# One transformer-style layer: RG-LRU and gated linear attention mixer, then squared-ReLU FFN

A Trainium2 kernel in Tile, and a series of changes to it. Each change is traced through the code, then its result is given.

The weights stream through one list of items: `issue_dma` loads a block into `raw`, `issue_split` cuts it into an F32R high part on ACT and a low part on DVE, and the item's `mm` runs three matmuls per product on PE. The items compute v, then q, k, the RG-LRU inputs and gates, the output projection and the FFN, with PSUM tiles tagged `b0` to `b7` holding one bank each. Work that follows a projection, such as the transposes for `lrT` and the steps of the linear attention, is put in `queues`, and `pop()` emits one step of each queue at the end of every item. `tc.manual_schedule()` keeps each engine's instructions in the order of the code, and Tile adds the waits for data and for slots. `raw`, `whi` and `wlo` have three slots each; the PSUM tags and the `p1` tags have one.

## The inputs

The reference program's inputs, by name, type and shape:

~~~text
x_prompt: float32 [1, 256, 2048]
x_sample: float32 [1, 256, 2048]
norm_mix_pre: float32 [1, 2048]
w_in: float32 [1, 2048, 5152]
rg_conv_w: float32 [1, 4, 1024]
rg_conv_b: float32 [1, 1024]
rg_a_w_fwd: float32 [1, 4, 256, 256]
rg_a_b_fwd: float32 [1, 1024]
rg_i_w_fwd: float32 [1, 4, 256, 256]
rg_i_b_fwd: float32 [1, 1024]
rg_lambda_fwd: float32 [1, 1024]
rg_a_w_bwd: float32 [1, 4, 256, 256]
rg_a_b_bwd: float32 [1, 1024]
rg_i_w_bwd: float32 [1, 4, 256, 256]
rg_i_b_bwd: float32 [1, 1024]
rg_lambda_bwd: float32 [1, 1024]
gla_gk_w_fwd: float32 [1, 16, 512]
gla_gk_b_fwd: float32 [1, 512]
gla_gk_w_bwd: float32 [1, 16, 512]
gla_gk_b_bwd: float32 [1, 512]
gla_norm: float32 [1, 256]
w_out: float32 [1, 2048, 2048]
norm_mix_post: float32 [1, 2048]
norm_ffn_pre: float32 [1, 2048]
w_up: float32 [1, 2048, 8192]
w_down: float32 [1, 8192, 2048]
norm_ffn_post: float32 [1, 2048]
~~~

## The kernel

This version passes the check below.

~~~python
from collections import deque
from contextlib import ExitStack
import concourse.bass as bass
import concourse.tile as tile
from concourse import mybir
from concourse._compat import with_exitstack
from concourse.masks import make_identity
F32 = mybir.dt.float32
F32R = mybir.dt.float32r
I32 = mybir.dt.int32
AF = mybir.ActivationFunctionType
ALU = mybir.AluOpType
PSUM = bass.MemoryType.PSUM
DRAM = bass.MemoryType.DRAM
P = 128
D = 2048
KD = D // P
TOK = 512
SEQ = 256
NT = TOK // P
H = 4
DK = 128
DV = 256
CH = 64
RANK = 16
FF = 4 * D
NG = 8
GF = FF // P // NG
EPS = 1e-6
VC = 352
C_CONVW = 0
C_CONVB = 32
C_AF, C_IF, C_AB, C_IB = 40, 48, 56, 64
C_LAM = 72
C_GKF, C_GKB = 88, 92
C_GN = 96
NVEC = 98
class Item:
    def __init__(self, src, n, mm, pre=None, post=None):
        self.src, self.n, self.mm, self.pre, self.post = src, n, mm, pre, post
@with_exitstack
def hymba_kernel(ctx: ExitStack, tc: tile.TileContext, x, wz, wv, wg, wo, wu, wd, vec, gkw, nw, out):
    nc = tc.nc
    act, dve, pe, pool = nc.scalar, nc.vector, nc.tensor, nc.gpsimd
    const = ctx.enter_context(tc.tile_pool(name="const", bufs=1))
    ring = ctx.enter_context(tc.tile_pool(name="ring", bufs=3))
    actp = ctx.enter_context(tc.tile_pool(name="actp", bufs=1))
    mrp = ctx.enter_context(tc.tile_pool(name="mrp", bufs=1))
    psp = ctx.enter_context(tc.tile_pool(name="psp", bufs=1, space=PSUM))
    drp = ctx.enter_context(tc.tile_pool(name="drp", bufs=1, space=DRAM))
    ctx.enter_context(tc.manual_schedule())
    def bank(i):
        return psp.tile([P, 512], F32, tag=f"b{i}", name=f"b{i}")
    items = []
    raws, splits = {}, {}
    state = {"dma": 0, "split": 0}
    def issue_dma(upto):
        while state["dma"] <= upto and state["dma"] < len(items):
            i = state["dma"]
            r = ring.tile([P, 1024], F32, tag="raw", name="raw")
            nc.sync.dma_start(out=r[:, :items[i].n], in_=items[i].src)
            raws[i] = r
            state["dma"] += 1
    def issue_split(upto):
        while state["split"] <= upto and state["split"] < len(items):
            i = state["split"]
            n = items[i].n
            r = raws.pop(i)
            hi = ring.tile([P, 1024], F32R, tag="whi", name="whi")
            lo = ring.tile([P, 1024], F32R, tag="wlo", name="wlo")
            act.copy(hi[:, :n], r[:, :n])
            dve.tensor_tensor(out=lo[:, :n], in0=r[:, :n], in1=hi[:, :n].bitcast(F32), op=ALU.subtract)
            splits[i] = (hi, lo)
            state["split"] += 1
    queues = [deque(), deque()]
    def pop():
        for q in queues:
            if q:
                q.popleft()()
    vecs = const.tile([P, NVEC], F32, name="vecs")
    gkw_sb = const.tile([48, 512], F32, name="gkw_sb")
    ident = const.tile([P, P], F32, name="ident")
    ones = const.tile([P, P], F32, name="ones")
    maskf = const.tile([P, P], I32, name="maskf")
    maskb = const.tile([P, P], I32, name="maskb")
    smask = const.tile([P, 520], F32, name="smask")
    nsp = const.tile([P, 32], F32, name="nsp")
    lrT = const.tile([48, TOK], F32, name="lrT")
    stat = const.tile([P, 48], F32, name="stat")
    half = const.tile([P, 1], F32, name="half")
    mr = mrp.tile([P, KD, TOK], F32, tag="mr", name="mr")
    def mr_row(t):
        return mr[:, 4 * t:4 * t + 4, :].rearrange("p a b -> p (a b)")
    for t in range(NT):
        nc.sync.dma_start(out=mr_row(t), in_=x[t * P:(t + 1) * P, :])
    actH = actp.tile([P, KD, TOK], F32R, tag="actH", name="actH")
    actL = actp.tile([P, KD, TOK], F32R, tag="actL", name="actL")
    def rstd_of(dst, src, n):
        pool.tensor_scalar(out=dst, in0=src, scalar1=1.0 / n, scalar2=EPS, op0=ALU.mult, op1=ALU.add)
        pool.tensor_tensor(out=dst, in0=dst, in1=half, op=ALU.pow)
    def split_T(h, t, j, b):
        ps = bank(b)
        for i in range(4):
            k = 4 * j + i
            pe.transpose(out=ps[:, i * P:(i + 1) * P], in_=h[:, k * P:(k + 1) * P], identity=ident)
        v = ps.rearrange("p (a b) -> p a b", b=P)
        hi = actH[:, 4 * j:4 * j + 4, t * P:(t + 1) * P]
        lo = actL[:, 4 * j:4 * j + 4, t * P:(t + 1) * P]
        act.copy(hi, v)
        dve.tensor_tensor(out=lo, in0=v, in1=hi.bitcast(F32), op=ALU.subtract)
    p1 = {}
    vs = {}
    def triple(ps, a, b, first, last):
        (ah, al), (bh, bl) = a, b
        pe.matmul(ps, lhsT=ah, rhs=bh, start=first, stop=False)
        pe.matmul(ps, lhsT=ah, rhs=bl, start=False, stop=False)
        pe.matmul(ps, lhsT=al, rhs=bh, start=False, stop=last)
    def v_mm(c, kp):
        def mm(hi, lo):
            if kp == 0:
                p1["vps"] = [bank(4 * (c % 2) + t) for t in range(NT)]
            for t in range(NT):
                ps = p1["vps"][t]
                for kk in range(2):
                    k = 2 * kp + kk
                    sl = slice(t * P, (t + 1) * P)
                    triple(ps[:, :VC], (actH[:, k, sl], actL[:, k, sl]),
                           (hi[:, kk * VC:(kk + 1) * VC], lo[:, kk * VC:(kk + 1) * VC]),
                           kp == 0 and kk == 0, kp == 7 and kk == 1)
        return mm
    def v_post(c):
        def post():
            v = p1["v"]
            for t in range(NT):
                ps = p1["vps"][t]
                if c == 0:
                    dve.tensor_copy(p1["lr"][:, t, :], ps[:, 0:48])
                    act.copy(v[:, t, 0:16], ps[:, 16:32])
                    act.copy(v[:, t, 16:VC - 32], ps[:, 48:VC])
                else:
                    o = c * VC - 32
                    (act.copy if t % 2 else dve.tensor_copy)(v[:, t, o:o + VC], ps[:, :VC])
            if c == 0:
                queues[0].append(lr_transpose)
                queues[0].append(lr_evac)
        return post
    def lr_transpose():
        p1["lrps"] = bank(4)
        for t in range(NT):
            pe.transpose(out=p1["lrps"][:48, t * P:(t + 1) * P], in_=p1["lr"][:, t, :], identity=ident)
    def lr_evac():
        act.copy(lrT, p1["lrps"][:48, :])
    for c in range(3):
        for kp in range(8):
            items.append(Item(wv[c, kp], 2 * VC, v_mm(c, kp), None, v_post(c) if kp == 7 else None))
    items[0].pre = lambda: open_p1()
    rot = {"n": 0}
    MAINB = [0, 1, 6, 7]
    def main_bank():
        b = bank(MAINB[rot["n"] % 4])
        rot["n"] += 1
        return b
    def zT_items(f, evac):
        st = {}
        def mk(hf):
            def mm(hi, lo):
                if hf == 0:
                    st["ps"] = main_bank()
                for kk in range(8):
                    k = 8 * hf + kk
                    sl = slice(kk * P, (kk + 1) * P)
                    triple(st["ps"], (hi[:, sl], lo[:, sl]), (actH[:, k, :], actL[:, k, :]), k == 0, k == 15)
            return mm
        items.append(Item(wz[f, 0], 1024, mk(0)))
        items.append(Item(wz[f, 1], 1024, mk(1), None, lambda: evac(st["ps"])))
    def wk(tag, dt=F32, shape=(P, TOK)):
        return p1["pool"].tile(list(shape), dt, tag=tag, name=tag)
    gd = {}
    def q_evac(h):
        def f(ps):
            q = wk("q")
            act.activation(q, ps, AF.Copy, scale=DK ** -0.5)
            gd["q", h] = q
        return f
    def k_evac(h):
        def f(ps):
            k = wk("k")
            dve.tensor_copy(k, ps)
            gd["k", h] = k
            steps = gla_steps(h)
            overlap(steps)
        return f
    def overlap(steps):
        pend = list(queues[0])
        keep = max(len(pend) - 2, 0)
        tail = pend[keep:]
        merged = []
        for n, step in enumerate(steps):
            if n < len(tail):
                merged.append(lambda a=tail[n], b=step: (a(), b()))
            else:
                merged.append(step)
        queues[0].clear()
        queues[0].extend(pend[:keep] + merged)
    def rev(t, lo, hi):
        return t[:, lo:hi][:, ::-1]
    def gla_steps(h):
        s = {}
        mA = mr[:, 8 + 2 * h, :]
        mB = mr[:, 9 + 2 * h, :]
        hv = slice(h * DV, (h + 1) * DV)
        v = p1["v"]
        def lg(d, b):
            ps = bank(b)
            pe.matmul(ps, lhsT=gkw_sb[32 * d:32 * d + RANK, h * DK:(h + 1) * DK],
                      rhs=lrT[32 * d:32 * d + RANK, :], start=True, stop=True)
            s["lg", d] = ps
        def decays(d):
            ps = s["lg", d]
            bias = vecs[:, (C_GKF, C_GKB)[d] + h:(C_GKF, C_GKB)[d] + h + 1]
            t1, t2, t3 = wk("t1"), wk("t2"), wk("t3")
            act.activation(t2, ps, AF.Abs, bias=bias)
            act.activation(t2, t2, AF.Exp, scale=-1.0)
            act.activation(t2, t2, AF.Ln, bias=1.0)
            dve.tensor_scalar(out=t1, in0=ps, scalar1=bias, scalar2=0.0, op0=ALU.add, op1=ALU.min)
            dve.tensor_tensor(out=t1, in0=t1, in1=t2, op=ALU.subtract)
            if d == 0:
                dve.tensor_tensor_scan(out=t3, data0=smask[:, 0:TOK], data1=t1, initial=0.0,
                                       op0=ALU.mult, op1=ALU.add)
            else:
                dve.tensor_tensor_scan(out=rev(t3, 0, TOK), data0=rev(smask, 1, TOK + 1), data1=rev(t1, 0, TOK),
                                       initial=0.0, op0=ALU.mult, op1=ALU.add)
            c3 = t3.rearrange("p (c i) -> p c i", i=CH)
            last = c3[:, :, CH - 1:CH] if d == 0 else c3[:, :, 0:1]
            dve.tensor_tensor(out=t2.rearrange("p (c i) -> p c i", i=CH), in0=last.to_broadcast([P, 8, CH]),
                              in1=c3, op=ALU.subtract)
            qe, ke, ks = wk(f"qe{d}"), wk(f"ke{d}"), wk(f"ks{d}")
            dec = p1["dec"].tile([P, 8], F32, tag=f"dec{d}", name=f"dec{d}")
            act.activation(qe, t3, AF.Exp, scale=1.0 / 16)
            act.activation(ke, t3, AF.Exp, scale=-1.0 / 16)
            act.activation(ks, t2, AF.Exp, scale=1.0 / 16)
            act.activation(dec, last.rearrange("p a b -> p (a b)"), AF.Exp, scale=1.0 / 16)
            q, k = gd["q", h], gd["k", h]
            dve.tensor_tensor(out=qe, in0=qe, in1=q, op=ALU.mult)
            dve.tensor_tensor(out=ke, in0=ke, in1=k, op=ALU.mult)
            dve.tensor_tensor(out=ks, in0=ks, in1=k, op=ALU.mult)
            s["qe", d], s["ke", d], s["ks", d], s["dec", d] = qe, ke, ks, dec
        def attn(d, b):
            ps = bank(b)
            for t in range(NT):
                sl = slice(t * P, (t + 1) * P)
                pe.matmul(ps[:, sl], lhsT=s["ke", d][:, sl], rhs=s["qe", d][:, sl], start=True, stop=True)
            s["at", d] = ps
        def select(d):
            dst = (mA, mB)[d]
            pool.memset(dst, 0.0)
            m = (maskf, maskb)[d]
            for t in range(NT):
                sl = slice(t * P, (t + 1) * P)
                dve.copy_predicated(out=dst[:, sl], mask=m, data=s["at", d][:, sl])
            if d == 1:
                dve.tensor_tensor(out=mA, in0=mA, in1=mB, op=ALU.add)
        def ksT(d, b):
            ps = bank(b)
            for t in range(NT):
                sl = slice(t * P, (t + 1) * P)
                pe.transpose(out=ps[:, sl], in_=s["ks", d][:, sl], identity=ident)
            s["ktps", d] = ps
        def ksT_evac(d):
            kt = wk(f"ke{d}")
            act.copy(kt, s["ktps", d])
            s["kt", d] = kt
        def kv(d, c, b):
            ps = bank(b)
            r0 = (c % 2) * CH
            for sq in range(2):
                t = 2 * sq + c // 2
                pe.matmul(ps[:, sq * DV:(sq + 1) * DV], lhsT=s["kt", d][r0:r0 + CH, t * P:(t + 1) * P],
                          rhs=v[r0:r0 + CH, t, hv], start=True, stop=True)
            s["kv", d, c] = ps
        order = {0: [0, 1, 2], 1: [3, 2, 1]}
        home = {(0, 0): "ks0", (0, 1): "t1", (0, 2): "t2", (1, 0): "ks1", (1, 1): "t3", (1, 2): None}
        def state_up(d, n):
            c = order[d][n]
            nxt = c + 1 if d == 0 else c - 1
            tg = home[d, n]
            S = mB if tg is None else wk(tg)
            ps = s["kv", d, c]
            if n == 0:
                dve.tensor_copy(S, ps)
            else:
                prev = s["S", d, c]
                for sq in range(2):
                    sl = slice(sq * DV, (sq + 1) * DV)
                    dve.scalar_tensor_tensor(out=S[:, sl], in0=prev[:, sl],
                                             scalar=s["dec", d][:, 4 * sq + c:4 * sq + c + 1],
                                             in1=ps[:, sl], op0=ALU.mult, op1=ALU.add)
            s["S", d, nxt] = S
        def o_intra(m, b):
            ps = bank(b)
            s["o", m] = ps
            vv = slice(h * DV + m * P, h * DV + (m + 1) * P)
            for t in range(NT):
                sl = slice(t * P, (t + 1) * P)
                pe.matmul(ps[:, sl], lhsT=v[:, t, vv], rhs=mA[:, sl], start=(t == 0), stop=False)
        def o_inter(d, m):
            ps = s["o", m]
            cs = (1, 2, 3) if d == 0 else (0, 1, 2)
            for c in cs:
                for sq in range(2):
                    o = sq * DV + m * P
                    sl = slice(sq * SEQ + c * CH, sq * SEQ + (c + 1) * CH)
                    pe.matmul(ps[:, sl], lhsT=s["S", d, c][:, o:o + P], rhs=s["qe", d][:, sl],
                              start=False, stop=(d == 1 and c == cs[-1] and sq == 1))
        def s0():
            lg(0, 2)
            lg(1, 3)
        def s1():
            decays(0)
        def s2():
            decays(1)
            attn(0, 4)
            ksT(0, 5)
        def s3():
            select(0)
            ksT_evac(0)
            attn(1, 2)
            ksT(1, 3)
        def s4():
            select(1)
            ksT_evac(1)
            kv(0, 0, 4)
            kv(0, 1, 5)
        def s5():
            state_up(0, 0)
            state_up(0, 1)
            kv(0, 2, 2)
            kv(1, 3, 3)
        def s6():
            state_up(0, 2)
            state_up(1, 0)
            kv(1, 2, 4)
            kv(1, 1, 5)
        def s7():
            state_up(1, 1)
            state_up(1, 2)
            for m in range(2):
                o_intra(m, 2 + m)
                o_inter(0, m)
        def s8():
            for m in range(2):
                o_inter(1, m)
        def s9():
            for m in range(2):
                dst = (mA, mB)[m]
                act.copy(dst, s["o", m])
                sq = wk(f"ke{m}")
                act.activation(sq, s["o", m], AF.Square)
                s["sq", m] = sq
        def s10():
            ps = bank(4)
            for m in range(2):
                pe.matmul(ps, lhsT=ones, rhs=s["sq", m], start=(m == 0), stop=(m == 1))
            s["ss"] = ps
        def s11():
            r = wk("rs")
            act.activation(r, s["ss"], AF.Ln, scale=1.0 / DV, bias=stat[:, 47:48])
            act.activation(r, r, AF.Exp, scale=-0.5)
            for m in range(2):
                dst = (mA, mB)[m]
                dve.scalar_tensor_tensor(out=dst, in0=dst, scalar=vecs[:, C_GN + m:C_GN + m + 1], in1=r,
                                         op0=ALU.mult, op1=ALU.mult)
            gd["done", h] = True
        return [s0, s1, s2, s3, s4, s5, s6, s7, s8, s9, s10, s11]
    rg = {}
    def rx_evac(ft):
        n, m = divmod(ft, 2)
        def f(ps):
            xp = p1["xp"]
            act.copy(xp[:, :, 2:2 + SEQ], ps.rearrange("p (s t) -> p s t", s=2))
            xc = wk(f"xc{m}")
            x3 = xc.rearrange("p (s t) -> p s t", s=2)
            dve.tensor_scalar(out=x3, in0=xp[:, :, 0:SEQ], scalar1=vecs[:, C_CONVW + ft:C_CONVW + ft + 1],
                              scalar2=vecs[:, C_CONVB + ft:C_CONVB + ft + 1], op0=ALU.mult, op1=ALU.add)
            for j in range(1, 4):
                c = C_CONVW + 8 * j + ft
                dve.scalar_tensor_tensor(out=x3, in0=xp[:, :, j:j + SEQ], scalar=vecs[:, c:c + 1], in1=x3,
                                         op0=ALU.mult, op1=ALU.add)
            if m == 0:
                rg["xch"] = wk("xch", F32R, (P, 2, TOK))
                rg["xcl"] = wk("xcl", F32R, (P, 2, TOK))
            act.copy(rg["xch"][:, m, :], xc)
            dve.tensor_tensor(out=rg["xcl"][:, m, :], in0=xc, in1=rg["xch"][:, m, :].bitcast(F32), op=ALU.subtract)
            rg["xc", m] = xc
        return f
    def gate_item(ft):
        n, m = divmod(ft, 2)
        s = {}
        cols = (C_AF, C_IF, C_AB, C_IB)
        def mm(hi, lo):
            for g in range(4):
                ps = main_bank()
                for kt in range(2):
                    sl = slice((2 * g + kt) * P, (2 * g + kt + 1) * P)
                    triple(ps, (hi[:, sl], lo[:, sl]), (rg["xch"][:, kt, :], rg["xcl"][:, kt, :]), kt == 0, kt == 1)
                s["ps", g] = ps
        def post():
            for g in range(4):
                o = wk(f"g{g}")
                act.activation(o, s["ps", g], AF.Sigmoid, bias=vecs[:, cols[g] + ft:cols[g] + ft + 1])
                s["g", g] = o
            s["T", 0], s["T", 1] = mr[:, ft, :], wk("T")
            for d in range(2):
                act.activation(s["T", d], s["g", 2 * d], AF.Tanh, scale=nsp[:, 16 + 8 * d + ft:17 + 8 * d + ft])
            queues[1].extend([r1, r2])
        def r1():
            for d in range(2):
                act.activation(s["g", 2 * d], s["g", 2 * d], AF.Exp, scale=nsp[:, 8 * d + ft:8 * d + ft + 1])
            for d in range(2):
                act.activation(s["T", d], s["T", d], AF.Sqrt)
            xc = rg["xc", m]
            for d in range(2):
                dve.tensor_tensor(out=s["g", 2 * d + 1], in0=s["g", 2 * d + 1], in1=xc, op=ALU.mult)
        def r2():
            for d in range(2):
                a, i, T = s["g", 2 * d], s["g", 2 * d + 1], s["T", d]
                dve.scalar_tensor_tensor(out=T, in0=a, scalar=1.0, in1=T, op0=ALU.add, op1=ALU.mult)
                dve.tensor_tensor(out=i, in0=i, in1=T, op=ALU.mult)
                for sq in range(2):
                    lo, hi = sq * SEQ, (sq + 1) * SEQ
                    w = (lambda t: t[:, lo:hi]) if d == 0 else (lambda t: rev(t, lo, hi))
                    dve.tensor_tensor_scan(out=w(T), data0=w(a), data1=w(i), initial=0.0, op0=ALU.mult, op1=ALU.add)
            dve.tensor_tensor(out=mr[:, ft, :], in0=s["T", 0], in1=s["T", 1], op=ALU.add)
            rg["done", ft] = True
        items.append(Item(wg[ft], 1024, mm, None, post))
    def g_evac(j):
        def f(ps):
            assert gd.get(("done", j // 2))
            t = wk("q")
            act.activation(t, ps, AF.Sigmoid)
            dve.tensor_tensor(out=t, in0=t, in1=ps, op=ALU.mult)
            dve.tensor_tensor(out=mr[:, 8 + j, :], in0=mr[:, 8 + j, :], in1=t, op=ALU.mult)
        return f
    def gate_evac(j):
        def f(ps):
            assert rg.get(("done", j))
            t, u = wk("k"), wk("q")
            act.activation(t, ps, AF.Square)
            dve.tensor_scalar(out=t, in0=t, scalar1=0.044715, scalar2=1.0, op0=ALU.mult, op1=ALU.add)
            dve.tensor_tensor(out=t, in0=t, in1=ps, op=ALU.mult)
            act.activation(u, t, AF.Tanh, scale=0.7978845608028654)
            dve.scalar_tensor_tensor(out=u, in0=u, scalar=1.0, in1=ps, op0=ALU.add, op1=ALU.mult)
            dve.scalar_tensor_tensor(out=mr[:, j, :], in0=mr[:, j, :], scalar=0.5, in1=u, op0=ALU.mult, op1=ALU.mult)
        return f
    for n in range(4):
        zT_items(n, q_evac(n))
        if n:
            gate_item(2 * n - 2)
        zT_items(4 + n, k_evac(n))
        if n:
            gate_item(2 * n - 1)
        zT_items(8 + 2 * n, rx_evac(2 * n))
        zT_items(9 + 2 * n, rx_evac(2 * n + 1))
    for j in range(8):
        zT_items(24 + j, g_evac(j))
        if j < 2:
            gate_item(6 + j)
    for j in range(8):
        zT_items(16 + j, gate_evac(j))
    def open_p1():
        st = ExitStack()
        p1["stack"] = st
        p1["pool"] = st.enter_context(tc.tile_pool(name="p1", bufs=1))
        p1["dec"] = st.enter_context(tc.tile_pool(name="decp", bufs=1))
        p1["v"] = wk("v", F32, (P, NT, H * DV))
        p1["lr"] = wk("lr", F32, (P, NT, 48))
        p1["xp"] = wk("xp", F32, (P, 2, SEQ + 3))
        pool.memset(p1["xp"][:, :, 0:2], 0.0)
        pool.memset(p1["xp"][:, :, SEQ + 2:SEQ + 3], 0.0)
    p2 = {}
    KPO = [4, 5, 6, 7, 0, 1, 2, 3]
    def mix_split(kp, s):
        sl = slice(s * 256, (s + 1) * 256)
        ks = slice(2 * kp, 2 * kp + 2)
        act.copy(actH[:, ks, sl], mr[:, ks, sl])
        dve.tensor_tensor(out=actL[:, ks, sl], in0=mr[:, ks, sl], in1=actH[:, ks, sl].bitcast(F32), op=ALU.subtract)
    def open_p2():
        while queues[0] or queues[1]:
            pop()
        p1["stack"].close()
        p2["f"] = ctx.enter_context(tc.tile_pool(name="fp", bufs=1))
        p2["pool"] = ctx.enter_context(tc.tile_pool(name="p2", bufs=2))
        p2["wpost"] = p2["f"].tile([P, D], F32, tag="wpost", name="wpost")
        nc.sync.dma_start(out=p2["wpost"], in_=nw[1:2, :].to_broadcast([P, D]))
    def g2_mm(s, c, j, kp):
        def mm(hi, lo):
            if j == 0:
                b0 = 2 * (c % 2)
                p2["ps"] = [bank(b0), bank(b0 + 1)]
            for i in range(2):
                t = 2 * s + i
                sl = slice(t * P, (t + 1) * P)
                for kk in range(2):
                    k = 2 * kp + kk
                    triple(p2["ps"][i], (actH[:, k, sl], actL[:, k, sl]),
                           (hi[:, kk * 512:(kk + 1) * 512], lo[:, kk * 512:(kk + 1) * 512]),
                           j == 0 and kk == 0, j == 7 and kk == 1)
        return mm
    def g2_pre(s, c, j):
        def pre():
            if s == 0 and c == 0:
                if j == 0:
                    open_p2()
                    mix_split(KPO[0], 0)
                if j < 7:
                    mix_split(KPO[j + 1], 0)
            if s == 0 and c == 1:
                mix_split(KPO[j], 1)
            if c == 0 and j == 0:
                p2["mw"] = [p2["pool"].tile([P, D], F32, tag=f"mw{i}", name=f"mw{i}", bufs=1) for i in range(2)]
            if s == 0 and c == 2 and j == 0:
                nc.sync.dma_start(out=mr_row(0), in_=x[0:P, :])
                nc.sync.dma_start(out=mr_row(1), in_=x[P:2 * P, :])
                nc.sync.dma_start(out=mr_row(3), in_=nw[2:3, :].to_broadcast([P, D]))
        return pre
    def g2_post(s, c):
        def post():
            for i in range(2):
                t = 2 * s + i
                ps = p2["ps"][i]
                sl = slice(c * 512, (c + 1) * 512)
                dve.tensor_tensor(out=p2["mw"][i][:, sl], in0=ps, in1=p2["wpost"][:, sl], op=ALU.mult)
                jk = p2["pool"].tile([P, 512], F32, tag="jk", name="jk")
                act.activation(jk, ps, AF.Square, accum_out=stat[:, 4 + 4 * t + c:5 + 4 * t + c])
                if c == 3:
                    queues[0].extend(tail_steps(t, p2["mw"][i]))
        return post
    x1d = drp.tile([TOK, D], F32, name="x1d")
    def tail_steps(t, mw):
        slot = mr_row(t % 2)
        rs = stat[:, 20 + t:21 + t]
        rs2 = stat[:, 24 + t:25 + t]
        def a():
            dve.tensor_reduce(out=rs, in_=stat[:, 4 + 4 * t:8 + 4 * t], axis=mybir.AxisListType.X, op=ALU.add)
            rstd_of(rs, rs, D)
            dve.scalar_tensor_tensor(out=mw, in0=mw, scalar=rs, in1=slot, op0=ALU.mult, op1=ALU.add)
            act.activation(slot, mw, AF.Square, accum_out=rs2)
            rstd_of(rs2, rs2, D)
        def b():
            nc.scalar.dma_start(out=x1d[t * P:(t + 1) * P, :], in_=mw)
            dve.scalar_tensor_tensor(out=slot, in0=mw, scalar=rs2, in1=mr_row(3), op0=ALU.mult, op1=ALU.mult)
        def c():
            split_T(slot, t, 0, 4)
            split_T(slot, t, 1, 5)
        def d():
            split_T(slot, t, 2, 6)
            split_T(slot, t, 3, 7)
            if t < 2:
                nc.scalar.dma_start(out=slot, in_=x[(t + 2) * P:(t + 3) * P, :])
        return [a, b, c, d]
    for s in range(2):
        for c in range(4):
            for j, kp in enumerate(KPO):
                items.append(Item(wo[c, kp], 1024, g2_mm(s, c, j, kp), g2_pre(s, c, j),
                                  g2_post(s, c) if j == 7 else None))
    def up_items(g, fi, banks, sl):
        st = {}
        w = sl.stop - sl.start
        ft = g * GF + fi
        def mk(hf):
            def mm(hi, lo):
                if g == 0 and fi == 0 and hf == 0 and sl.start == 0:
                    p2["fH"] = p2["f"].tile([P, GF, TOK], F32R, tag="fH", name="fH")
                    p2["fL"] = p2["f"].tile([P, GF, TOK], F32R, tag="fL", name="fL")
                if hf == 0:
                    st["ps"] = bank(banks[fi % len(banks)])
                for kk in range(8):
                    k = 8 * hf + kk
                    ws = slice(kk * P, (kk + 1) * P)
                    triple(st["ps"][:, :w], (hi[:, ws], lo[:, ws]), (actH[:, k, sl], actL[:, k, sl]), k == 0, k == 15)
            return mm
        def post():
            ps = st["ps"][:, :w]
            r = p2["pool"].tile([P, 512], F32, tag="jk", name="jk")
            f = p2["pool"].tile([P, 512], F32, tag="ft", name="ft")
            act.activation(r[:, :w], ps, AF.Relu)
            dve.scalar_tensor_tensor(out=f[:, :w], in0=ps, scalar=0.0, in1=r[:, :w], op0=ALU.max, op1=ALU.mult)
            act.copy(p2["fH"][:, fi, sl], f[:, :w])
            dve.tensor_tensor(out=p2["fL"][:, fi, sl], in0=f[:, :w], in1=p2["fH"][:, fi, sl].bitcast(F32),
                              op=ALU.subtract)
        items.append(Item(wu[ft, 0], 1024, mk(0)))
        items.append(Item(wu[ft, 1], 1024, mk(1), None, post))
    def down_items(g):
        last = g == NG - 1
        for c in range(4):
            st = {}
            for kp in range(4):
                def mm(hi, lo, c=c, kp=kp, st=st):
                    if kp == 0:
                        b0 = 4 if c % 2 == 0 else 0
                        st["ps"] = [bank(b0 + t) for t in range(NT)]
                    for t in range(NT):
                        sl = slice(t * P, (t + 1) * P)
                        for kk in range(2):
                            k = 2 * kp + kk
                            triple(st["ps"][t], (p2["fH"][:, k, sl], p2["fL"][:, k, sl]),
                                   (hi[:, kk * 512:(kk + 1) * 512], lo[:, kk * 512:(kk + 1) * 512]),
                                   k == 0, k == GF - 1)
                def post(c=c, st=st):
                    cs = slice(c * 512, (c + 1) * 512)
                    for t in range(NT):
                        y = p2["y"][:, t, cs]
                        if g == 0:
                            if t % 2:
                                act.copy(y, st["ps"][t])
                            else:
                                dve.tensor_copy(y, st["ps"][t])
                            continue
                        dve.tensor_tensor(out=y, in0=st["ps"][t], in1=y, op=ALU.add)
                        if last:
                            jk = p2["pool"].tile([P, 512], F32, tag="jk", name="jk")
                            act.activation(jk, y, AF.Square, accum_out=stat[:, 4 + 4 * t + c:5 + 4 * t + c])
                            dve.tensor_tensor(out=y, in0=y, in1=p2["wpost2"][:, cs], op=ALU.mult)
                    if last and c == 3:
                        for t in range(NT):
                            final(t)
                def pre(c=c, kp=kp):
                    if g == 0 and c == 0 and kp == 0:
                        while queues[0]:
                            pop()
                        p2["y"] = mrp.tile([P, NT, D], F32, tag="mr", name="y")
                        p2["wpost2"] = p2["f"].tile([P, D], F32, tag="wpost", name="wpost2")
                        nc.sync.dma_start(out=p2["wpost2"], in_=nw[3:4, :].to_broadcast([P, D]))
                    if last and c == 0 and kp == 0:
                        p2["x1"] = actp.tile([P, NT, D], F32, tag="actH", name="x1")
                        for t in range(NT):
                            nc.scalar.dma_start(out=p2["x1"][:, t, :], in_=x1d[t * P:(t + 1) * P, :])
                items.append(Item(wd[g, c, kp], 1024, mm, pre, post if kp == 3 else None))
    def final(t):
        rs = stat[:, 20 + t:21 + t]
        dve.tensor_reduce(out=rs, in_=stat[:, 4 + 4 * t:8 + 4 * t], axis=mybir.AxisListType.X, op=ALU.add)
        rstd_of(rs, rs, D)
        dve.scalar_tensor_tensor(out=p2["x1"][:, t, :], in0=p2["y"][:, t, :], scalar=rs, in1=p2["x1"][:, t, :],
                                 op0=ALU.mult, op1=ALU.add)
        (nc.sync, nc.scalar)[t % 2].dma_start(out=out[t * P:(t + 1) * P, :], in_=p2["x1"][:, t, :])
    for fi in range(GF):
        up_items(0, fi, [0, 1, 2, 3], slice(0, 256))
    for fi in range(GF):
        up_items(0, fi, [4, 5, 6, 7], slice(256, 512))
    for g in range(NG):
        if g:
            for fi in range(GF):
                up_items(g, fi, [4, 5, 6, 7], slice(0, TOK))
        down_items(g)
    make_identity(nc, ident)
    pool.memset(half, -0.5)
    p0s = ExitStack()
    p0 = p0s.enter_context(tc.tile_pool(name="p0", bufs=2))
    wpre = p0.tile([P, D], F32, name="wpre", bufs=1)
    nc.scalar.dma_start(out=wpre, in_=nw[0:1, :].to_broadcast([P, D]))
    nc.scalar.dma_start(out=vecs, in_=vec)
    nc.scalar.dma_start(out=gkw_sb, in_=gkw)
    issue_dma(2)
    for t in range(NT):
        hh = p0.tile([P, D], F32, tag="h", name="h")
        act.activation(hh, mr_row(t), AF.Square, accum_out=stat[:, t:t + 1])
        rstd_of(stat[:, t:t + 1], stat[:, t:t + 1], D)
        dve.scalar_tensor_tensor(out=hh, in0=mr_row(t), scalar=stat[:, t:t + 1], in1=wpre, op0=ALU.mult, op1=ALU.mult)
        for j in range(4):
            split_T(hh, t, j, (4 * t + j) % 8)
    pool.memset(ones, 1.0)
    pool.memset(stat[:, 47:48], EPS)
    pool.memset(smask, 1.0)
    pool.memset(smask[:, 0:512].rearrange("p (c i) -> p c i", i=CH)[:, :, 0:1], 0.0)
    pool.memset(smask[:, 512:513], 0.0)
    mt = p0.tile([P, 2, P], F32, name="mt", bufs=1)
    pool.affine_select(out=mt[:, 0, :], in_=ones, pattern=[[1, P]], compare_op=ALU.is_ge, fill=0.0, base=0,
                       channel_multiplier=-1)
    pool.affine_select(out=mt[:, 1, :], in_=ones, pattern=[[-1, P]], compare_op=ALU.is_ge, fill=0.0, base=0,
                       channel_multiplier=1)
    pool.memset(mt[0:CH, 0, CH:P], 0.0)
    pool.memset(mt[CH:P, 1, 0:CH], 0.0)
    dve.tensor_copy(maskf, mt[:, 0, :])
    dve.tensor_copy(maskb, mt[:, 1, :])
    lam = vecs[:, C_LAM:C_LAM + 16]
    e = p0.tile([P, 6, 16], F32, name="sp", bufs=1)
    act.activation(e[:, 0], lam, AF.Abs)
    act.activation(e[:, 0], e[:, 0], AF.Exp, scale=-1.0)
    dve.tensor_scalar(out=e[:, 1], in0=e[:, 0], scalar1=2.0, scalar2=None, op0=ALU.add)
    dve.reciprocal(out=e[:, 1], in_=e[:, 1])
    dve.tensor_tensor(out=e[:, 1], in0=e[:, 0], in1=e[:, 1], op=ALU.mult)
    dve.tensor_tensor(out=e[:, 2], in0=e[:, 1], in1=e[:, 1], op=ALU.mult)
    dve.memset(e[:, 3], 2.0 / 17)
    for k in range(15, 0, -2):
        dve.tensor_tensor(out=e[:, 3], in0=e[:, 3], in1=e[:, 2], op=ALU.mult)
        dve.tensor_scalar(out=e[:, 3], in0=e[:, 3], scalar1=2.0 / k, scalar2=None, op0=ALU.add)
    dve.tensor_tensor(out=e[:, 3], in0=e[:, 3], in1=e[:, 1], op=ALU.mult)
    dve.tensor_scalar(out=e[:, 4], in0=lam, scalar1=-1.0, scalar2=0.0, op0=ALU.mult, op1=ALU.max)
    dve.tensor_tensor(out=e[:, 3], in0=e[:, 3], in1=e[:, 4], op=ALU.add)
    dve.tensor_scalar(out=nsp[:, 0:16], in0=e[:, 3], scalar1=-8.0, scalar2=None, op0=ALU.mult)
    dve.tensor_scalar(out=nsp[:, 16:32], in0=e[:, 3], scalar1=4.0, scalar2=None, op0=ALU.mult)
    p0s.close()
    issue_split(1)
    for i, it in enumerate(items):
        if it.pre:
            it.pre()
        issue_split(i + 2)
        issue_dma(i + 5)
        it.mm(*splits.pop(i))
        if it.post:
            it.post()
        pop()
_INS = ["x", "wz", "wv", "wg", "wo", "wu", "wd", "vec", "gkw", "nw"]
def _pack(inputs):
    import numpy as np
    g = {k: np.asarray(v) for k, v in inputs.items()}
    c = np.ascontiguousarray
    a = {}
    a["x"] = c(np.concatenate([g["x_prompt"].reshape(-1, D), g["x_sample"].reshape(-1, D)], 0))
    w = g["w_in"][0]
    rx, rgt, q, k, v, gg, lrf, lrb = np.split(w, [1024, 2048, 2560, 3072, 4096, 5120, 5136], axis=1)
    z = np.concatenate([q, k, rx, rgt, gg], 1)
    def stat_tiles(m):
        n = m.shape[1] // P
        return c(m.reshape(2, 8, P, n, P).transpose(3, 0, 2, 1, 4).reshape(n, 2, P, 1024))
    a["wz"] = stat_tiles(z)
    vv = np.concatenate([lrf, v[:, :16], lrb, v[:, 16:]], 1)
    a["wv"] = c(vv.reshape(8, 2, P, 3, VC).transpose(3, 0, 2, 1, 4).reshape(3, 8, P, 2 * VC))
    gates = np.stack([g[n][0] for n in ("rg_a_w_fwd", "rg_i_w_fwd", "rg_a_w_bwd", "rg_i_w_bwd")], 0)
    a["wg"] = c(gates.reshape(4, 4, 2, P, 2, P).transpose(1, 4, 3, 0, 2, 5).reshape(8, P, 1024))
    def mov_tiles(m):
        n = m.shape[0] // 256
        return c(m.reshape(n, 2, P, 4, 512).transpose(3, 0, 2, 1, 4).reshape(4, n, P, 1024))
    a["wo"] = mov_tiles(g["w_out"][0])
    a["wu"] = stat_tiles(g["w_up"][0])
    a["wd"] = c(g["w_down"][0].reshape(NG, 4, 2, P, 4, 512).transpose(0, 4, 1, 3, 2, 5).reshape(NG, 4, 4, P, 1024))
    cols = [g["rg_conv_w"][0].reshape(4, 8, P).transpose(2, 0, 1).reshape(P, 32)]
    for n in ("rg_conv_b", "rg_a_b_fwd", "rg_i_b_fwd", "rg_a_b_bwd", "rg_i_b_bwd", "rg_lambda_fwd", "rg_lambda_bwd",
              "gla_gk_b_fwd", "gla_gk_b_bwd", "gla_norm"):
        cols.append(g[n][0].reshape(-1, P).T)
    a["vec"] = c(np.concatenate(cols, 1))
    gk = np.zeros((48, 512), g["gla_gk_w_fwd"].dtype)
    gk[0:16] = g["gla_gk_w_fwd"][0]
    gk[32:48] = g["gla_gk_w_bwd"][0]
    a["gkw"] = gk
    a["nw"] = c(np.stack([g[n][0] for n in ("norm_mix_pre", "norm_mix_post", "norm_ffn_pre", "norm_ffn_post")], 0))
    return a
def kernel(**inputs):
    import concourse.bacc as _bacc
    import concourse.tile as _tile
    from concourse import mybir as _mybir
    from concourse.bass_utils import run_bass_kernel_spmd as _run
    packed = _pack(inputs)
    nc = _bacc.Bacc("TRN2", target_bir_lowering=False, num_devices=1)
    arrays, args = {}, []
    for name in _INS:
        arr = packed[name]
        arrays[f"in_{name}_dram"] = arr
        args.append(nc.dram_tensor(f"in_{name}_dram", arr.shape, _mybir.dt.from_np(arr.dtype), kind="ExternalInput").ap())
    args.append(nc.dram_tensor("out_0_dram", (TOK, D), F32, kind="ExternalOutput").ap())
    with _tile.TileContext(nc) as tc:
        hymba_kernel(tc, *args)
    r = _run(nc, [arrays], core_ids=[0])
    o = r.results[0]["out_0_dram"]
    return o[:SEQ].reshape(1, SEQ, D), o[SEQ:].reshape(1, SEQ, D)
~~~

## The check

Each version is built for the chip and then run in the instruction-level simulator with its race detector on. The run must end, and the outputs must be finite and agree with the reference within bounds. A version can fail by a data race (a PSUM bank conflict among them), a semaphore race, a deadlock, NaN or inf, wrong values, a read of memory that it has not written, or a refusal by the build. The simulator fills memory that was never written with NaN and refuses most reads of bytes that still belong to an earlier tile. Tile gives a tile its slot at its first write; tiles of one tag take their slots in the order in which the code first writes them, while other ready work may be reordered; a deadlock over slots is found when the kernel is built.

## Change 1, to the kernel above

~~~diff
--- before.py
+++ after.py
@@ -145,7 +145,7 @@
                 queues[0].append(lr_evac)
         return post
     def lr_transpose():
-        p1["lrps"] = bank(4)
+        p1["lrps"] = bank(2 if False else 4)
         for t in range(NT):
             pe.transpose(out=p1["lrps"][:48, t * P:(t + 1) * P], in_=p1["lr"][:, t, :], identity=ident)
     def lr_evac():
@@ -187,21 +187,8 @@
             k = wk("k")
             dve.tensor_copy(k, ps)
             gd["k", h] = k
-            steps = gla_steps(h)
-            overlap(steps)
+            queues[0].extend(gla_steps(h))
         return f
-    def overlap(steps):
-        pend = list(queues[0])
-        keep = max(len(pend) - 2, 0)
-        tail = pend[keep:]
-        merged = []
-        for n, step in enumerate(steps):
-            if n < len(tail):
-                merged.append(lambda a=tail[n], b=step: (a(), b()))
-            else:
-                merged.append(step)
-        queues[0].clear()
-        queues[0].extend(pend[:keep] + merged)
     def rev(t, lo, hi):
         return t[:, lo:hi][:, ::-1]
     def gla_steps(h):
@@ -371,6 +358,8 @@
                 dve.scalar_tensor_tensor(out=dst, in0=dst, scalar=vecs[:, C_GN + m:C_GN + m + 1], in1=r,
                                          op0=ALU.mult, op1=ALU.mult)
             gd["done", h] = True
+        if h == 0:
+            return [s0, s1, s2, s3, s4, s5, s6, s7, s8, s9, s10, s11]
         return [s0, s1, s2, s3, s4, s5, s6, s7, s8, s9, s10, s11]
     rg = {}
     def rx_evac(ft):
~~~

The change removes `overlap`, so each head's `gla_steps` queue behind all pending steps, and adds two conditionals that select what was there before. Two things are to be checked: whether `gd["done", h]` is set before each `g_evac` asserts it, and whether both `decays` calls of a head read its `q` tile before a later evacuation writes the next tile of that tag.

Each item pops one step of `queues[0]`. `k_evac` posts in items 27, 36, 46 and 56, so the twelve steps of heads 0 to 3 fill items 27–38, 39–50, 51–62 and 63–74. `g_evac` first asserts heads 0 to 3 in items 63, 69, 73 and 77, so every `gd["done", h]` is set before its assert.

`decays` runs in `s1` and `s2`: for head 2, items 52 and 53. `q_evac(3)` is the post of item 53 and precedes that item's `pop()`. Its `act.activation(q, ps, AF.Copy, scale=DK ** -0.5)` needs the one `q` slot, held by head 2's tile until `decays(1)` multiplies `qe` by it. That product needs `act.activation(qe, t3, AF.Exp, scale=1.0 / 16)`, emitted later on ScalarE, whose queue the Trainium skill (PSUM — Partial Sum Buffer) calls strict FIFO.

The Copy waits for the product, the product for the Exp, the Exp for the Copy. Split 56 stalls behind it, starving `raw`, and the Copy's source keeps `b0`. `g_evac(0)` in item 63 would meet head 3's unread `q` likewise, ten items later.

Verdict: it deadlocks.

Result: the version deadlocked.

~~~text
DeadlockException: Deadlock detected!
Tile q_2514 (needed by I-2515, InstActivation from kernel.py::182) is waiting for a slot of tag 'q' (without tag= or offset=, a tile's tag is its name) of pool 'p1' (bufs=1); all of that tag's slots are held by q_2014.
Tile raw_2551 (needed by I-2552, InstDMACopy from kernel.py::61) is waiting for a slot of tag 'raw' (without tag= or offset=, a tile's tag is its name) of pool 'ring' (bufs=3); all of that tag's slots are held by raw_2394, raw_2436, raw_2488.
Tile b0_2574 (needed by I-2575, InstMatmult from kernel.py::115) is waiting for a slot of tag 'b0' (without tag= or offset=, a tile's tag is its name) of pool 'psp' (bufs=1); all of that tag's slots are held by b0_2438.
If the tiles on a line above must be live at the same time, raise bufs= for their tag or give some of them another tag.
[cut]
~~~

## Change 2, to the kernel above

~~~diff
--- before.py
+++ after.py
@@ -145,7 +145,7 @@
                 queues[0].append(lr_evac)
         return post
     def lr_transpose():
-        p1["lrps"] = bank(4)
+        p1["lrps"] = bank(0)
         for t in range(NT):
             pe.transpose(out=p1["lrps"][:48, t * P:(t + 1) * P], in_=p1["lr"][:, t, :], identity=ident)
     def lr_evac():
~~~

The change makes `lr_transpose` write its transposes to bank `b0` where it used `b4`. Two things are to be checked: whether `v_post(0)` has issued every read of the `vps` tile in `b0` before `lr_transpose` first writes there, and whether `lr_evac` can release `b0` for the `v_mm` group with `c == 2` without waiting on that group.

In item 7, `v_post(0)` reads the `b0` tile three times: `dve.tensor_copy(p1["lr"][:, t, :], ps[:, 0:48])` and two `act.copy` calls into `v`. It queues `lr_transpose` after its loop, and the `pop()` of the same item emits the transposes. Those reads need only matmuls up to item 7, which precede the transposes on PE, so the one `b0` slot comes free without later PE work. The four blocks of 128 columns fill 512 fp32 columns, exactly one bank.

`lr_evac` is emitted by the `pop()` of item 8. Ahead of it on ACT in that item is the copy of split 10, which takes the `whi` slot of item 7, and item 7's matmuls also precede the transposes. So `act.copy(lrT, p1["lrps"][:48, :])` runs and releases `b0`. Items 8 to 15 accumulate in b4 to b7; `c == 2` first writes `b0` in item 16, eight items after `lr_evac` was emitted. That group waits for `lr_evac`, and `lr_evac` waits for nothing of that group, so no circle forms.

Verdict: it passes the check.

Result: the version passed the check.

## Change 3, on top of change 2

~~~diff
--- before.py
+++ after.py
@@ -141,6 +141,7 @@
                     o = c * VC - 32
                     (act.copy if t % 2 else dve.tensor_copy)(v[:, t, o:o + VC], ps[:, :VC])
             if c == 0:
+                queues[0].append(lambda: None)
                 queues[0].append(lr_transpose)
                 queues[0].append(lr_evac)
         return post
@@ -700,13 +701,14 @@
     dve.tensor_scalar(out=nsp[:, 0:16], in0=e[:, 3], scalar1=-8.0, scalar2=None, op0=ALU.mult)
     dve.tensor_scalar(out=nsp[:, 16:32], in0=e[:, 3], scalar1=4.0, scalar2=None, op0=ALU.mult)
     p0s.close()
-    issue_split(1)
+    issue_split(2)
+    issue_dma(5)
     for i, it in enumerate(items):
         if it.pre:
             it.pre()
-        issue_split(i + 2)
-        issue_dma(i + 5)
         it.mm(*splits.pop(i))
+        issue_split(i + 3)
+        issue_dma(i + 6)
         if it.post:
             it.post()
         pop()
~~~

The change delays `lr_transpose` and `lr_evac` by one item, primes three splits, and issues later splits and loads after each item's matmuls. Two things are to be checked: whether `lrps` takes and leaves `b0` between the `v_mm` groups that use that bank, and whether each `raw`, `whi` and `wlo` slot is released by work issued before its next first write.

The `pop()` of item 7 takes the empty step, that of item 8 `lr_transpose`, that of item 9 `lr_evac`. `v_post(0)` emitted every read of the old `b0` tile in item 7, so the transposes wait only for work up to there, plus item 8's matmuls ahead of them on PE. Items 8 to 15 write b4 to b7. On ACT, `lr_evac` follows split 12, which needs item 9's matmuls to release `whi` 9; these follow the transposes, which do not need `lr_evac`. `c == 2` first writes `b0` in item 16, after `lr_evac`.

`issue_split(2)` puts splits 0 to 2 in three `whi` and three `wlo` slots, and `issue_dma(5)` reuses the three `raw` slots they read. In item i, split i + 3 takes the slots of item i, whose last readers, `it.mm(*splits.pop(i))`, stand one line above. Load i + 6 takes the `raw` slot of i + 3, read by the `act.copy` and `dve.tensor_tensor` of the split just emitted. Item i's own operands were split three items earlier, or before the loop. Every slot wait points to earlier work.

Verdict: it passes the check.

Result: the version passed the check.
